# A change to a kernel

A Trainium2 kernel in Tile. Each change is traced through the code before it is run; then its result is given, and at the end why.

## The inputs

From the reference program:

~~~python
D_MODEL = 1024
BATCH = 1
SEQ = 1024
DEPTH = 1
HEAD_DIM = 64
D_ATTN = D_MODEL // 2
D_RWKV = D_MODEL - D_ATTN
D_MIX = D_ATTN + D_RWKV
N_ATTN_HEADS = D_ATTN // HEAD_DIM
N_RWKV_HEADS = D_RWKV // HEAD_DIM
DILATED_BRANCHES = ((128, 1), (512, 4), (2048, 16))
Q_BLOCK = 128
LORA_DECAY = 32
LORA_AAA = 32
LORA_MV = 32
LORA_GATE = 96
D_FF = 4 * D_MODEL
NORM_EPS = 1e-6
GN_EPS = 64e-5
N_SHIFT = 3 * D_RWKV + LORA_DECAY + LORA_AAA + LORA_GATE
N_COLS_FIRST = 3 * D_ATTN + N_SHIFT
N_COLS_REST = N_COLS_FIRST + LORA_MV
kernel_name = "hybrid_dilated_attn_rwkv7_sandwich"
_drawn_inputs = setup_inputs
def setup_inputs(seed: int = 0) -> dict:
    key = jax.random.key(seed)
    ks = iter(jax.random.split(key, 40))
    f32 = jnp.float32
    nrm = lambda shape, scale: jax.random.normal(next(ks), shape, f32) * scale
    gain = lambda shape: 1.0 + nrm(shape, 0.05)
    L1 = DEPTH - 1
    return {
        "x": nrm((BATCH, SEQ, D_MODEL), 1.0),
        "norm_mix_pre": gain((DEPTH, D_MODEL)),
        "norm_mix_post": gain((DEPTH, D_MODEL)),
        "norm_ffn_pre": gain((DEPTH, D_MODEL)),
        "norm_ffn_post": gain((DEPTH, D_MODEL)),
        "w_in_first": nrm((D_MODEL, N_COLS_FIRST), D_MODEL ** -0.5),
        "w_in_rest": nrm((L1, D_MODEL, N_COLS_REST), D_MODEL ** -0.5),
        "mu_shift": jax.random.uniform(next(ks), (DEPTH, N_SHIFT), f32),
        "mu_shift_mv": jax.random.uniform(next(ks), (L1, LORA_MV), f32),
        "attn_out_gain": gain((DEPTH, D_ATTN)),
        "decay_w0": jax.random.uniform(next(ks), (DEPTH, D_RWKV), f32, -5.0, 0.0),
        "decay_up": nrm((DEPTH, LORA_DECAY, D_RWKV), 0.5 * LORA_DECAY ** -0.5),
        "aaa_a0": nrm((DEPTH, D_RWKV), 0.1),
        "aaa_up": nrm((DEPTH, LORA_AAA, D_RWKV), 0.5 * LORA_AAA ** -0.5),
        "mv_v0": nrm((L1, D_RWKV), 0.5),
        "mv_up": nrm((L1, LORA_MV, D_RWKV), 0.5 * LORA_MV ** -0.5),
        "gate_up": nrm((DEPTH, LORA_GATE, D_RWKV), LORA_GATE ** -0.5),
        "k_k": 0.85 + nrm((DEPTH, D_RWKV), 0.1),
        "k_a": 1.0 + nrm((DEPTH, D_RWKV), 0.1),
        "r_k": nrm((DEPTH, N_RWKV_HEADS, HEAD_DIM), 0.1),
        "gn_w": gain((DEPTH, D_RWKV)),
        "gn_b": nrm((DEPTH, D_RWKV), 0.02),
        "w_out": nrm((DEPTH, D_MIX, D_MODEL), D_MIX ** -0.5),
        "w_ffn_up": nrm((DEPTH, D_MODEL, D_FF), D_MODEL ** -0.5),
        "w_ffn_down": nrm((DEPTH, D_FF, D_MODEL), D_FF ** -0.5),
    }
def setup_inputs(seed=0):
    import zlib
    import numpy as np
    out = dict(_drawn_inputs(seed))
    spreads = {}
    factors = {'decay_up': 5.252, 'aaa_a0': 3.836, 'gn_w': 3.302, 'gn_b': 8.0}
    for name, (base, spread) in spreads.items():
        noise = np.random.default_rng([zlib.crc32(name.encode()), seed]).standard_normal(out[name].shape)
        drawn = base * np.exp(spread * noise) if base else spread * noise
        out[name] = __import__('jax').numpy.asarray(drawn.astype(out[name].dtype))
    for name, factor in factors.items():
        out[name] = (out[name] * factor).astype(out[name].dtype)
    return out
~~~

## The kernel

This version passes the check below. Parts that the changes do not touch are left out, as marked.

~~~python
import math
import numpy as np
import concourse.bass as bass
import concourse.tile as tile
from concourse import mybir
F32 = mybir.dt.float32
F32R = mybir.dt.float32r
I32 = mybir.dt.int32
AF = mybir.ActivationFunctionType
OP = mybir.AluOpType
AX = mybir.AxisListType
PSUM = bass.MemoryType.PSUM
DRAM = bass.MemoryType.DRAM
P = 128
S = 1024
D = 1024
KB = D // P
NH = 8
DH = 64
CH = 64
DFF = 4 * D
NORM_EPS = 1e-6
GN_EPS = 64e-5
MAGIC = 0x5F3759DF
DECAY = 0.5 * math.exp(-0.5)
NEG = 1e30
XG = (0, 1, 0, 1, 1, 0, 1, 0)
PRI = (300, 600, 3500, 2500)
PC_GPRE, PC_GFFN, PC_GATT, PC_MU, PC_MUL = 0, 8, 16, 20, 32
PC_W0, PC_A0, PC_KK, PC_KA, PC_RK, PC_N = 34, 38, 42, 46, 50, 54
CC_ID, CC_CENT, CC_BONE, CC_MASK, CC_MK32, CC_N = 0, 128, 256, 258, 450, 514
def hybrid_kernel(tc, x, par, cst, strip, win, wup_lora, gup, gnwb, grow, wout, wup, wdown, out, dbg=None, upto=9):
    nc = tc.nc
    PE, V, A, G = nc.tensor, nc.vector, nc.scalar, nc.gpsimd
    dbg = dbg or {}
    def mm(o, lhsT, rhs, start=True, stop=True):
        return PE.matmul(o, lhsT, rhs, start=start, stop=stop, skip_group_check=True)
    def mm3(o, lh, ll, rh, rl, start, stop):
        mm(o, lh, rh, start, False)
        mm(o, ll, rh, False, False)
        mm(o, lh, rl, False, stop)
    with (
        tc.tile_pool(name="const", bufs=1) as cp,
        tc.tile_pool(name="stage", bufs=2) as stg,
        tc.tile_pool(name="small", bufs=2) as sm,
        tc.tile_pool(name="psum", bufs=2, space=PSUM) as ps,
        tc.tile_pool(name="dram", bufs=1, space=DRAM) as dp,
    ):
        c = cp.tile([P, CC_N], F32, name="cst")
        pr = cp.tile([P, PC_N], F32, name="par")
        ident = c[:, CC_ID:CC_ID + 128]
        cent = c[:, CC_CENT:CC_CENT + 128]
        bone = c[:, CC_BONE:CC_BONE + 2]
        mask = c[:, CC_MASK:CC_MASK + 192].rearrange("p (a t) -> p a t", a=3)
        def rsqrt(y, xin, n, nm, tg=""):
            p = xin.shape[0]
            ti = sm.tile([P, 64], I32, name=f"rsi_{nm}", tag="rsi" + tg)[:p, :n]
            m = sm.tile([P, 64], F32, name=f"rsm_{nm}", tag="rsm" + tg)[:p, :n]
            V.tensor_scalar(ti, xin.bitcast(I32), 1, None, op0=OP.logical_shift_right)
            V.tensor_scalar(y.bitcast(I32), ti, -1, MAGIC, op0=OP.mult, op1=OP.add)
            for _ in range(3):
                V.tensor_tensor(m, y, y, OP.mult)
                V.scalar_tensor_tensor(m, m, -0.5, xin, OP.mult, OP.mult)
                V.scalar_tensor_tensor(y, m, 1.5, y, OP.add, OP.mult)
        eps = cp.tile([P, 1], F32, name="eps")
        V.memset(eps, NORM_EPS)
        eps1 = cp.tile([P, 1], F32, name="eps1")
        A.activation(eps1, eps, AF.Sqrt)
        def rstd1(y, ssum, nm):
            sq_, v_, m = (sm.tile([P, 1], F32, name=f"r1{c_}_{nm}", tag="r1" + c_, bufs=4) for c_ in "svm")
            A.activation(sq_, ssum, AF.Sqrt, scale=1.0 / D, bias=eps)
            V.tensor_scalar(v_, ssum, -0.5 / D, -0.5 * NORM_EPS, op0=OP.mult, op1=OP.add)
            V.reciprocal(y, sq_)
            V.tensor_tensor(m, y, y, OP.mult)
            V.tensor_tensor(m, m, v_, OP.mult)
            V.scalar_tensor_tensor(y, m, 1.5, y, OP.add, OP.mult)
        r_d = dp.tile([S, 512], F32, name="r_d")
        a_d = dp.tile([S, 512], F32, name="a_d")
        g_d = dp.tile([S, 512], F32, name="g_d")
        x_d = dp.tile([S, D], F32, name="x_d")
        t_d = dp.tile([2, 512, S], F32, name="t_d")
        zs_d = dp.tile([24, P, S], F32, name="zs_d")
        n_d = [dp.tile([16, 4160], F32, name=f"n_d{i}") for i in range(3)]
        z_d = [dp.tile([16, 4160], F32, name=f"z_d{i}") for i in range(3)]
        left = tc.tile_pool(name="hT", bufs=1)
        hpool = left.__enter__()
        hT = hpool.tile([P, 2, KB, S], F32R, name="hT", tag="big")
        ev_ctx = tc.tile_pool(name="ev", bufs=2)
        evp = ev_ctx.__enter__()
        def gcopy(dst, src):
            G.tensor_scalar(dst, src, 1.0, 0.0, op0=OP.mult, op1=OP.add)
        def load_w(src, nm):
            raw = stg.tile([P, KB, P], F32, name=f"wr_{nm}", tag="wr")
            nc.sync.dma_start(raw, src)
            hi = stg.tile([P, KB, P], F32R, name=f"wh_{nm}", tag="wh")
            lo = stg.tile([P, KB, P], F32R, name=f"wl_{nm}", tag="wl")
            A.activation(hi, raw, AF.Copy)
            return raw, hi, lo
        wslab = lambda i: win[i].rearrange("p (k m) -> p k m", k=KB)
        def proj_mm(nm, hf, hi, lo):
            pz = ps.tile([P, 512], F32, name=f"z_{nm}_{hf}", tag="z")
            ts = slice(hf * 512, hf * 512 + 512)
            for k in range(KB):
                mm3(pz, hi[:, k, :], lo[:, k, :], hT[:, 0, k, ts], hT[:, 1, k, ts], k == 0, k == KB - 1)
            return pz
        def proj(nm, blk, evac):
            raw, hi, lo = load_w(wslab(blk), nm)
            G.tensor_tensor(lo, raw, hi.bitcast(F32), OP.subtract)
            for hf in range(2):
                evac(hf, proj_mm(nm, hf, hi, lo))
        l0_ctx = tc.tile_pool(name="lora0", bufs=1, side="right")
        l0 = l0_ctx.__enter__()
        mu1 = cp.tile([P, 14], F32, name="mu1")
        zl = l0.tile([P, S], F32, name="zl")
        z2 = l0.tile([32, S + 1], F32, name="z2")
        with tc.tile_pool(name="xin", bufs=1, side="right") as xp:
            ss = cp.tile([P, 8], F32, name="ss0")
            rstd = cp.tile([P, 8], F32, name="rstd0")
            gpre = xp.tile([P, D], F32, name="gpre")
            xs = {}
            def load_x(t):
                xs[t] = xp.tile([P, D], F32, name=f"x{t}")
                nc.sync.dma_start(xs[t], x[t * P:(t + 1) * P, :])
            def norm_x(t):
                xt, tt = xs[t], slice(t * P, (t + 1) * P)
                sq = xp.tile([P, D], mybir.dt.bfloat16, name=f"xsq{t}", tag="sq")
                A.activation(sq, xt, AF.Square, accum_out=ss[:, t:t + 1])
                if XG[t]:
                    xg = xp.tile([P, D], F32, name=f"xg{t}", tag="xg", bufs=2)
                    G.tensor_tensor(xg, xt, gpre, OP.mult)
                rstd1(rstd[:, t:t + 1], ss[:, t:t + 1], f"x{t}")
                if XG[t]:
                    V.tensor_scalar(xt, xg, rstd[:, t:t + 1], None, op0=OP.mult)
                else:
                    V.scalar_tensor_tensor(xt, xt, rstd[:, t:t + 1], gpre, OP.mult, OP.mult)
                for q in range(2):
                    tag = ("w", "w") if t % 2 == 0 else ("a", "b")
                    pt = ps.tile([P, 4, P], F32, name=f"xT{t}_{q}", tag=tag[q], bufs=2 if tag[q] == "w" else 1)
                    for b in range(4):
# ... lines 140 to 144 left out
            def shift_evac(dst, pz, hf, mu, mu_1, carry):
                o = hf * 512
                A.activation(dst[:, o:o + 512], pz, AF.Copy, scale=mu_1)
                if hf == 0:
                    V.tensor_scalar(carry, pz[:, 511:512], mu, None, op0=OP.mult)
                else:
                    V.tensor_tensor(dst[:, o:o + 1], dst[:, o:o + 1], carry, OP.add)
                V.scalar_tensor_tensor(dst[:, o + 1:o + 512], pz[:, 0:511], mu, dst[:, o + 1:o + 512], OP.mult, OP.add)
# ... lines 153 to 168 left out
            cl = sm.tile([P, 1], F32, name="carl", tag="carry")
            V.memset(z2[:, 0:1], 0.0)
            def low1(hf):
                shift_evac(zl, proj_mm("L1", hf, hi1, lo1), hf, pr[:, PC_MUL:PC_MUL + 1], mu1[:, 12:13], cl)
            def low2(hf):
                pz = ps.tile([P, 512], F32, name=f"z_L2_{hf}", tag="z")
                ts = slice(hf * 512, hf * 512 + 512)
                for k in range(KB):
                    for q in range(2):
                        mm(pz, hi2[:, k, :], hT[:, q, k, ts], k == 0 and q == 0, k == KB - 1 and q == 1)
                zt = xp.tile([32, 512], F32, name=f"zt{hf}", tag="zt")
                A.activation(zt, pz[32:64, :], AF.Copy)
                V.tensor_tensor(z2[:, 1 + hf * 512:513 + hf * 512], pz[0:32, :], zt, OP.add)
# ... lines 182 to 189 left out
            scanm = l0.tile([P, S], F32, name="scanm")
            G.memset(scanm, 1.0)
            G.memset(scanm[:, 0:S:64], 0.0)
            lur = l0.tile([P, 2, 512], F32, name="lur")
            for r in range(4):
                nc.sync.dma_start(lur[32 * r:32 * r + 32], wup_lora)
            luh = l0.tile([P, 2, 512], F32R, name="luh")
            LU = l0.tile([P, 2, 512], F32R, name="LU")
            gr = l0.tile([P, 512], F32, name="gr")
# ... lines 199 to 201 left out
            gh = l0.tile([P, 512], F32R, name="gh")
            gl = l0.tile([P, 512], F32R, name="gl")
# ... lines 204 to 208 left out
            zero = l0.tile([P, 520], F32, name="zero")
# ... lines 210 to 213 left out
            TW = l0.tile([P, S], F32R, name="TW")
            TA = l0.tile([P, S], F32R, name="TA")
            th = l0.tile([32, S], F32, name="th")
            xa0 = l0.tile([32, S], F32, name="xa0")
# ... lines 218 to 225 left out
        w0h = cp.tile([P, 8], F32, name="w0h")
        V.tensor_scalar(w0h, pr[:, PC_W0:PC_W0 + 8], 0.5, None, op0=OP.mult)
        ka2 = cp.tile([P, 8], F32, name="ka2")
        V.tensor_scalar(ka2[:, 0:4], pr[:, PC_KA:PC_KA + 4], 0.5, None, op0=OP.mult)
        V.tensor_scalar(ka2[:, 4:8], pr[:, PC_KA:PC_KA + 4], -0.5, 1.0, op0=OP.mult, op1=OP.add)
        mk32 = cp.tile([P, 64], I32, name="mk32")
        V.tensor_copy(mk32, c[:, CC_MK32:CC_MK32 + 64])
        with tc.tile_pool(name="lora", bufs=1, side="right") as lp:
            for b in range(4):
                for q, T_ in ((0, TW), (1, TA)):
                    tl2 = lp.tile([P, S], F32, name=f"tl{b}_{q}", tag="tl2", bufs=2)
                    for hf in range(2):
                        pw = ps.tile([P, 512], F32, name=f"pw_{b}_{q}_{hf}", tag="w")
                        mm(pw, LU[:, q, b * P:(b + 1) * P], T_[:, hf * 512:hf * 512 + 512])
                        A.activation(tl2[:, hf * 512:hf * 512 + 512], pw, AF.Tanh, scale=0.5, bias=w0h[:, 4 * q + b:4 * q + b + 1])
                    if q == 0:
                        G.tensor_scalar(tl2, tl2, 1.0, 1.0, op0=OP.mult, op1=OP.add)
                        cm = lp.tile([P, S], F32, name=f"cm{b}", tag="cm")
# ... lines 244 to 246 left out
            sg = lp.tile([P, S], F32, name="sg")
            V.memset(sg[32:64], 0.0)
            V.tensor_scalar(sg[0:32], z2[:, 1:], mu1[0:32, 13:14], None, op0=OP.mult)
            V.scalar_tensor_tensor(sg[0:32], z2[:, 0:S], pr[0:32, PC_MUL + 1:PC_MUL + 2], sg[0:32], OP.mult, OP.add)
            A.activation(sg[0:32], sg[0:32], AF.Tanh, scale=0.5)
# ... lines 252 to 254 left out
            sgh = lp.tile([P, S], F32R, name="sgh")
            sgl = lp.tile([P, S], F32R, name="sgl")
            A.activation(sgh, sg, AF.Copy)
            V.tensor_tensor(sgl, sg, sgh.bitcast(F32), OP.subtract)
            for t in range(8):
                pg = ps.tile([P, 512], F32, name=f"g{t}", tag="w")
                tt = slice(t * P, (t + 1) * P)
                mm3(pg, sgh[:, tt], sgl[:, tt], gh, gl, True, True)
                go = lp.tile([P, 512], F32, name=f"go{t}", tag="go", bufs=2)
                A.activation(go, pg, AF.Copy)
                nc.scalar.dma_start(g_d[t * P:(t + 1) * P, :], go)
        l0_ctx.__exit__(None, None, None)
        rk_ctx = tc.tile_pool(name="rwkv", bufs=1, side="right")
        rp = rk_ctx.__enter__()
        def d_full(d, h):
            v = d[h * 8:h * 8 + 8]
            return bass.AP(tensor=v.tensor, offset=v.offset, ap=[[64, 64], [4160, 8], [1, 64]])
        def d_blk(d):
            v = d[0:16]
            return bass.AP(tensor=v.tensor, offset=v.offset, ap=[[1040, 64], [64, 16], [1, 16]])
        NC8 = 8
        NBUF = 2
        own = (slice(0, 64), slice(64, 128))
        def names(B, qt):
            nm = f"{B}_{qt}"
            def t5(name, tag=None, bufs=1):
                return rp.tile([P, 512], F32, name=f"{name}_{nm}", tag=tag or name, bufs=bufs)
            def t8(name, tag=None, bufs=1):
                return rp.tile([P, NC8, 64], F32, name=f"{name}_{nm}", tag=tag or name, bufs=bufs)
            def bank(name, tag, shape=(P, NC8, 64), bufs=1):
                return ps.tile(list(shape), F32, name=f"{name}_{nm}", tag=tag, bufs=bufs)
            return nm, slice(qt * 256, qt * 256 + 256), slice(2 * B * P, 2 * (B + 1) * P), t5, t8, bank
        c3 = lambda ap: ap.rearrange("p (c t) -> p c t", c=NC8)
        fl = lambda ap: ap.rearrange("p a t -> p (a t)")
        two = lambda ap: ap.rearrange("p (a t) -> p a t", a=2)
# ... lines 290 to 292 left out
        def stage_a(B, qt):
            nm, ts, bs, t5, t8, bank = names(B, qt)
            col = lambda base, a: pr[:, base + 2 * B + a:base + 2 * B + a + 1]
            cum, k_, tha, r_ = t5("cum"), t5("kz"), t5("tha"), t5("rz")
            nc.sync.dma_start(two(cum), rows(t_d[0, bs, ts]))
            nc.sync.dma_start(two(k_), slabs(4 + 2 * B, ts))
            nc.sync.dma_start(two(tha), rows(t_d[1, bs, ts]))
            nc.sync.dma_start(two(r_), slabs(2 * B, ts))
            Pt = rp.tile([P, NC8, 65], F32, name=f"P_{nm}", tag="P")
            G.memset(Pt[:, :, 0:1], 1.0)
# ... lines 303 to 305 left out
            Pc = sm.tile([P, NC8], F32, name=f"Pc_{nm}", tag="Pc", bufs=4)
            G.tensor_scalar(Pc, Pt[:, :, 64], 1.0, 0.0, op0=OP.mult, op1=OP.add)
            sq = t5("sq")
            for a, hv in enumerate(halves):
                A.activation(sq[:, hv], k_[:, hv], AF.Square, scale=col(PC_KK, a))
            pst = bank("pst", "a", (P, 512))
            for t in range(4):
                mm(pst[:, 2 * t:2 * t + 2], sq[:, t * P:(t + 1) * P], bone)
            n1 = sm.tile([P, 8], F32, name=f"n1_{nm}", tag="n1")
            n2 = sm.tile([P, 8], F32, name=f"n2_{nm}", tag="n2")
            V.tensor_scalar(n1, pst[:, 0:8], 1e-24, None, op0=OP.max)
            rsqrt(n2, n1, 8, f"kk{nm}", "k")
            nb = t5("nb", "sq")
            V.tensor_copy(nb.rearrange("p (a c) -> p a c", c=64), n2.unsqueeze(2).to_broadcast([P, 8, 64]))
            pn = bank("pn", "a", (P, 512))
            for t in range(4):
                PE.transpose(pn[:, t * P:(t + 1) * P], nb[:, t * P:(t + 1) * P], ident)
            kk = t5("kk")
            for a, hv in enumerate(halves):
                V.scalar_tensor_tensor(kk[:, hv], k_[:, hv], col(PC_KK, a), pn[:, hv], OP.mult, OP.mult)
            AM = rp.tile([P, NC8, 3, 64], F32, name=f"AM_{nm}", tag="AM", bufs=3)
            K3 = rp.tile([P, NC8, 3, 64], F32, name=f"K3_{nm}", tag="K3")
            G.tensor_tensor(AM[:, :, 1, :], c3(r_), Pt[:, :, 1:65], OP.mult)
            V.tensor_tensor(AM[0:64, :, 0, :], c3(kk)[0:64], Pt[0:64, :, 0:64], OP.mult)
            G.tensor_tensor(AM[64:128, :, 2, :], c3(kk)[64:128], Pt[64:128, :, 0:64], OP.mult)
            b2 = t5("b2", "sq")
            V.scalar_tensor_tensor(b2, tha, 1.0, kk, OP.add, OP.mult)
            V.tensor_tensor(K3[0:64, :, 0, :], c3(b2)[0:64], c3(Pi)[0:64], OP.mult)
            V.tensor_tensor(K3[64:128, :, 2, :], c3(b2)[64:128], c3(Pi)[64:128], OP.mult)
# ... lines 335 to 340 left out
            RBK = rp.tile([P, 2, NC8, 64], F32, name=f"RBK_{nm}", tag="RBK", bufs=3)
            N = t8("N", bufs=2)
            mb = lambda i, sl: mask[sl, i:i + 1, :].to_broadcast([sl.stop - sl.start, 4, 64])
            lo, hi, al = own[0], own[1], slice(0, 128)
            for g in range(2):
                cs = slice(4 * g, 4 * g + 4)
                p0, p1 = (ps.tile([P, 4, P], F32, name=f"p{h}_{nm}_{g}", tag="w") for h in range(2))
                for i in range(4):
                    cc = 4 * g + i
                    mm(p0[:, i], fl(K3[lo, cc, 0:2]), fl(AM[lo, cc, 0:2]))
                    mm(p1[:, i], fl(K3[hi, cc, 1:3]), fl(AM[hi, cc, 1:3]))
                V.tensor_tensor(N[lo, cs], p0[lo, :, 0:64], mb(2, lo), OP.mult)
                V.tensor_tensor(N[hi, cs], p1[hi, :, 64:128], mb(2, hi), OP.mult)
# ... lines 354 to 356 left out
                V.tensor_tensor(RBK[:, 1, cs], p1[:, :, 0:64], mb(0, al), OP.mult)
            nd = n_d[(4 * B + qt) % 3]
            for h in range(2):
                nc.sync.dma_start(d_full(nd, h), N[own[h]])
            for a, hv in enumerate(halves):
                V.scalar_tensor_tensor(r_[:, hv], r_[:, hv], col(PC_RK, a), km[:, hv], OP.mult, OP.mult)
            bon = sm.tile([P, 8], F32, name=f"bon_{nm}", tag="bon", bufs=4)
            pb = bank("pb", "a", (P, 512))
            for t in range(4):
                mm(pb[:, 2 * t:2 * t + 2], r_[:, t * P:(t + 1) * P], bone)
            V.tensor_copy(bon, pb[:, 0:8])
            TK = rp.tile([P, 2, NC8, 64], F32, name=f"TK_{nm}", tag="TK", bufs=3)
            for h in range(2):
                pt = bank(f"ptk{h}", "a")
                for cc in range(NC8):
                    PE.transpose(pt[:, cc], fl(K3[own[h], cc, h:h + 2]), ident[own[h], own[h]])
                A.activation(TK[:, h], pt, AF.Copy)
            return dict(AM=AM, RBK=RBK, N=N, TK=TK, bon=bon, Pc=Pc)
        def stage_b(B, qt, st):
            nm, ts, bs, t5, t8, bank = names(B, qt)
            N = st["N"]
            nd, zd = n_d[(4 * B + qt) % 3], z_d[(4 * B + qt) % 3]
            Gt = rp.tile([64, 16, 16], F32, name=f"G_{nm}", tag="G", bufs=2)
            nc.sync.dma_start(Gt, d_blk(nd))
            Zt = rp.tile([64, 16, 16], F32, name=f"Zt_{nm}", tag="Zt")
# ... lines 382 to 385 left out
            tmp = rp.tile([64, 256], F32, name=f"tmp_{nm}", tag="tmp")
            for i in range(13, -1, -1):
                nj, nk = 14 - i, 15 - i
                t = tmp[:, :nj * nk].rearrange("p (j k) -> p j k", j=nj)
                V.tensor_tensor(t, Gt[:, i, i + 1:].unsqueeze(1).to_broadcast([64, nj, nk]),
                                Zt[:, i + 1:, i + 2:].rearrange("p k j -> p j k"), OP.mult)
                V.tensor_reduce(Zt[:, i, i + 2:], t, axis=AX.X, op=OP.add)
            nc.sync.dma_start(d_blk(zd), Zt)
            Z = t8("Z", bufs=2)
            for h in range(2):
                nc.sync.dma_start(Z[own[h]], d_full(zd, h))
            X, W = t8("X"), t8("W")
            V.transpose(fl(X), fl(Z))
            pu = bank("qu1", "b")
            for cc in range(NC8):
                for h in (0, 64):
                    mm(pu[h:h + 64, cc], N[h:h + 64, cc], X[h:h + 64, cc])
            A.activation(W, pu, AF.Copy)
            pu = bank("qu2", "b")
            for cc in range(NC8):
                for h in (0, 64):
                    mm(pu[h:h + 64, cc], W[h:h + 64, cc], Z[h:h + 64, cc])
            V.copy_predicated(Z, mk32.unsqueeze(1).to_broadcast([P, NC8, 64]), pu)
            V.transpose(fl(X), fl(Z))
            pu = bank("qu3", "b", (P, NC8, 32))
            for cc in range(NC8):
                for h in (0, 64):
                    mm(pu[h + 32:h + 64, cc], N[h:h + 32, cc, 32:64], X[h:h + 32, cc, 0:32])
            for h in (0, 64):
                A.activation(W[h + 32:h + 64, :, 0:32], pu[h + 32:h + 64], AF.Copy)
            pu = bank("qu4", "b", (P, NC8, 32))
            for cc in range(NC8):
                for h in (0, 64):
                    mm(pu[h:h + 32, cc], W[h + 32:h + 64, cc, 0:32], Z[h + 32:h + 64, cc, 32:64])
            for h in (0, 64):
                A.activation(Z[h:h + 32, :, 32:64], pu[h:h + 32], AF.Copy)
            st["Z"] = Z
        def stage_c(B, qt, st, prev):
            nm, ts, bs, t5, t8, bank = names(B, qt)
            AM, RBK, TK, Z, bon, Pc = (st[k] for k in ("AM", "RBK", "TK", "Z", "bon", "Pc"))
            v_ = t5("vz")
            nc.sync.dma_start(two(v_), slabs(8 + 2 * B, ts))
            HV = rp.tile([P, 2, NC8, 64], F32, name=f"HV_{nm}", tag="HV")
            VU = rp.tile([P, 2, NC8, 64], F32, name=f"VU_{nm}", tag="VU")
            pv = bank("pv", "y", (P, 4, 2, 64))
            for t in range(4):
                PE.transpose(fl(pv[:, t]), v_[:, t * P:(t + 1) * P], ident)
            mv = sm.tile([P, 4, 2], F32, name=f"mv_{nm}", tag="mv")
            V.tensor_reduce(fl(mv), pv.rearrange("p t h c -> p (t h) c"), axis=AX.X, op=OP.add)
            V.tensor_scalar(fl(mv), fl(mv), 1.0 / DH, None, op0=OP.mult)
            bv = rp.tile([P, 2, 2 * P], F32, name=f"bv_{nm}", tag="bv")
            for a in range(2):
                V.tensor_tensor(bv[:, :, a * P:(a + 1) * P].rearrange("p t (h c) -> p t h c", h=2), pv[:, 2 * a:2 * a + 2],
                                bon[:, 4 * a:4 * a + 4].rearrange("p (t h) -> p t h", h=2).unsqueeze(3).to_broadcast([P, 2, 2, 64]), OP.mult)
            for q in range(2):
                for h in range(2):
                    V.tensor_tensor(HV[own[1 - h], h, q::2, :], pv[own[q], :, h, :],
                                    mv[own[q], :, h:h + 1].to_broadcast([64, 4, 64]), OP.subtract)
            A.activation(VU[64:128, 0], HV[64:128, 0], AF.Copy)
            A.activation(VU[0:64, 1], HV[0:64, 1], AF.Copy)
            for h in range(2):
                if prev is None:
                    G.memset(HV[own[h], h, 0:8:4, :], 0.0)
                else:
                    A.activation(HV[own[h], h, 0:8:4, :], prev[own[h]], AF.Copy)
            nxt = rp.tile([P, 2, 64], F32, name=f"Hn_{nm}", tag="Hn", bufs=2) if qt < 3 else None
            for ci in range(4):
                pc = ps.tile([P, 3, 2, 64], F32, name=f"pc_{nm}_{ci}", tag="c", bufs=1)
                cs = [(a, h, 4 * a + ci) for a in range(2) for h in range(2)]
                for a, h, cc in cs:
                    mm(pc[own[h], 0, a], AM[:, cc, 2 * h, :], HV[:, h, cc, :])
                Rt = sm.tile([P, 2, 64], F32, name=f"R_{nm}_{ci}", tag="R")
                A.activation(Rt, pc[:, 0], AF.Copy)
                for a, h, cc in cs:
                    lastmm = mm(pc[own[h], 1, a], Z[own[h], cc], Rt[own[h], a])
                V.tensor_scalar(VU[own[0], 0, ci:8:4, :], pc[own[0], 1], -0.5, None, op0=OP.mult)
                A.activation(VU[own[1], 1, ci:8:4, :], pc[own[1], 1], AF.Copy, scale=-0.5)
                if ci == 3 and qt == 3:
                    break
                for a, h, cc in cs:
                    mm(pc[own[h], 2, a], TK[:, h, cc, :], VU[:, h, cc, :])
                HP = sm.tile([P, 2, 64], F32, name=f"HP_{nm}_{ci}", tag="HP")
                for a, h, cc in cs:
                    hs = own[h]
                    A.activation(HP[hs, a], HV[hs, h, cc, :], AF.Copy, scale=Pc[hs, cc:cc + 1])
                    dst = nxt[hs, a] if ci == 3 else HV[hs, h, cc + 1, :]
                    V.scalar_tensor_tensor(dst, pc[hs, 2, a], Pc[hs, cc:cc + 1], HP[hs, a], OP.mult, OP.add)
            py = [ps.tile([P, 4, 64], F32, name=f"py{h}_{nm}", tag="w") for h in range(2)]
            with tc.issue_after(lastmm.ins):
                for cc in range(NC8):
                    o = own[cc % 2]
                    for h in range(2):
                        mm(py[h][o, cc // 2], RBK[:, h, cc, :], VU[:, h, cc, :], True, False)
                        mm(py[h][o, cc // 2], AM[own[h], cc, 1, :], HV[own[h], h, cc, :], False, True)
            ysq = rp.tile([P, 2, 4, 64], F32, name=f"ysq_{nm}", tag="ysq")
            for h in range(2):
                A.activation(ysq[:, h], py[h], AF.Square)
            vr = sm.tile([P, 8], F32, name=f"vr_{nm}", tag="vr")
            rs = sm.tile([P, 8], F32, name=f"rs_{nm}", tag="rs")
            V.tensor_reduce(vr, ysq.rearrange("p h t c -> p (h t) c"), axis=AX.X, op=OP.add)
            V.tensor_scalar(vr, vr, 1.0 / DH, GN_EPS, op0=OP.mult, op1=OP.add)
            rsqrt(rs, vr, 8, f"gn{nm}", "g")
            yo = rp.tile([P, 2, 2 * P], F32, name=f"yo_{nm}", tag="yo")
            for h in range(2):
                V.tensor_tensor(yo.rearrange("p t (a c) -> p a t c", a=2)[:, :, :, own[h]], py[h].rearrange("p (a t) c -> p a t c", a=2),
                                rs[:, 4 * h:4 * h + 4].rearrange("p (a t) -> p a t", a=2).unsqueeze(3).to_broadcast([P, 2, 2, 64]), OP.mult)
            gg = rp.tile([P, 2, 2 * P], F32, name=f"gg_{nm}", tag="gg")
            nc.sync.dma_start(gg, g_d[ts, bs].rearrange("(t p) c -> p t c", p=P))
            gn = rp.tile([P, 2, 2 * P], F32, name=f"gn_{nm}", tag="gn")
            for q in range(2):
                nc.sync.dma_start(gn[:, q], gnwb[q:q + 1, bs].to_broadcast([P, 2 * P]))
            G.tensor_tensor(yo, yo, gn[:, 0].unsqueeze(1).to_broadcast([P, 2, 2 * P]), OP.mult)
            G.tensor_tensor(bv, bv, gn[:, 1].unsqueeze(1).to_broadcast([P, 2, 2 * P]), OP.add)
            V.tensor_tensor(yo, yo, bv, OP.add)
            G.tensor_tensor(yo, yo, gg, OP.mult)
            nc.sync.dma_start(r_d[ts, bs].rearrange("(t p) c -> p t c", p=P), yo)
            return nxt
        def proj_spill(nm, i, shift):
            last = [None]
            def ev(hf, pz):
                zt_ = evp.tile([P, 512], F32, name=f"ev_{nm}_{hf}", tag="ev", bufs=3)
                if shift:
                    zb = evp.tile([P, 513], F32, name=f"eb_{nm}_{hf}", tag="eb")
                    if hf == 0:
                        G.memset(zb[:, 0:1], 0.0)
                    else:
                        gcopy(zb[:, 0:1], last[0][:, 512:513])
                    last[0] = zb
                    A.activation(zb[:, 1:513], pz, AF.Copy, scale=pr[:, PC_MU + i:PC_MU + i + 1])
                    A.activation(zt_, pz, AF.Copy, scale=mu1[:, i:i + 1])
                    G.tensor_tensor(zt_, zt_, zb[:, 0:512], OP.add)
                else:
                    A.activation(zt_, pz, AF.Copy)
                nc.sync.dma_start(zs_d[i, :, hf * 512:hf * 512 + 512], zt_)
            proj(nm, 2 + i, ev)
        inproj = [(f"{n}{b}", 4 * j + b, True) for B in range(2) for j, n in ((1, "k"), (0, "r"), (2, "v")) for b in (2 * B, 2 * B + 1)]
        inproj += [(f"{n}{p}", 12 + 4 * j + p, False) for p in range(4) for j, n in ((0, "aq"), (1, "ak"), (2, "av"))]
        units = [(B, qt) for B in range(2) for qt in range(4)]
        state, H = {}, None
        for u in inproj[:4]:
            proj_spill(*u)
        for n in range(10):
# ... lines 528 to 533 left out
            if 0 <= n - 2 < 8:
                with tc.high_priority(offset=PRI[2]):
                    H = stage_c(*units[n - 2], state.pop(n - 2), H)
            for u in inproj[3 * n + 4:min(3 * n + 7, 18)]:
                proj_spill(*u)
        rk_ctx.__exit__(None, None, None)
        ev_ctx.__exit__(None, None, None)
        ev_ctx = tc.tile_pool(name="ev2", bufs=2)
        evp = ev_ctx.__enter__()
        w2_ctx = tc.tile_pool(name="w2", bufs=4, side="right")
        w2p = w2_ctx.__enter__()
        at_ctx = tc.tile_pool(name="attn", bufs=2, side="right")
        ap_ = at_ctx.__enter__()
        stripT = ap_.tile([P, S], F32, name="stripT", bufs=1)
        nc.sync.dma_start(stripT, strip)
        def attn_pair(p):
            QS, KH, KL = [], [], []
            for h in range(2):
                qr = ap_.tile([P, S], F32, name=f"qr{p}_{h}", tag="raw")
                for d in range(2):
                    nc.sync.dma_start(qr[own[d]], zs_d[12 + p, h * 64:h * 64 + 64, :])
                qs = ap_.tile([P, S], F32R, name=f"qs{p}_{h}", tag="qs")
# ... lines 556 to 558 left out
            for h in range(2):
                kr = ap_.tile([P, S], F32, name=f"kr{p}_{h}", tag="raw")
                for d in range(2):
                    nc.sync.dma_start(kr[own[d]], zs_d[16 + p, h * 64:h * 64 + 64, :])
                kh = ap_.tile([P, S], F32R, name=f"kh{p}_{h}", tag="kh")
                kl = ap_.tile([P, S], F32R, name=f"kl{p}_{h}", tag="kl")
# ... lines 565 to 568 left out
            vT = ap_.tile([P, S], F32, name=f"vT{p}", tag="raw")
            nc.sync.dma_start(vT, zs_d[20 + p])
            Vt = ap_.tile([P, 8, P], F32, name=f"Vt{p}", tag="Vt", bufs=1)
            for q in range(2):
                pt = ps.tile([P, 4, P], F32, name=f"vt{p}_{q}", tag="y", bufs=1)
# ... lines 574 to 576 left out
            den = sm.tile([P, 8, 2], F32, name=f"den{p}", tag="den")
            rden = sm.tile([P, 8, 2], F32, name=f"rden{p}", tag="rden")
            for qg in range(2):
                po = ps.tile([P, 4, P], F32, name=f"po{p}_{qg}", tag="b", bufs=1)
                for ii in range(4):
# ... lines 582 to 584 left out
                    for h in range(2):
                        Sx = ap_.tile([P, S], F32, name=f"S{p}_{i}_{h}", tag="Sx", bufs=3)
                        mn = sm.tile([P, 2], F32, name=f"mn{p}_{i}_{h}", tag="mn", bufs=4)
                        nbk = 1 if w <= 512 else 2
                        for k in range(nbk):
                            lo, hi = 512 * k, min(w, 512 * k + 512)
                            pS = ps.tile([P, 512], F32, name=f"pS{p}_{i}_{h}_{k}", tag="w")
# ... lines 592 to 599 left out
                        PT = ap_.tile([P, 8, P], F32, name=f"PT{p}_{i}_{h}", tag="PT", bufs=3)
                        for k in range(nbk):
                            nb_ = min(4, i + 1 - 4 * k)
                            pt = ps.tile([P, 4, P], F32, name=f"pT{p}_{i}_{h}_{k}", tag="ac"[k], bufs=1)
# ... lines 604 to 613 left out
                oT = ap_.tile([P, 4, P], F32, name=f"oT{p}_{qg}", tag="oT", bufs=1)
                A.activation(oT, po, AF.Copy)
                pt = ps.tile([P, 4, P], F32, name=f"pot{p}_{qg}", tag="y", bufs=1)
# ... lines 617 to 619 left out
                ao = ap_.tile([P, 4, 2, 64], F32, name=f"ao{p}_{qg}", tag="ao", bufs=1)
# ... lines 621 to 624 left out
        WO = {}
        def load_wo(k, pool, tag):
            raw = stg.tile([P, D], F32, name=f"wo{k}", tag="wr")
            nc.sync.dma_start(raw, wout[k * P:(k + 1) * P, :])
            w = WO[k] = pool.tile([P, 2, D], F32R, name=f"WO{k}", tag=tag, bufs=4)
            if k < 4:
                ga = pr[:, PC_GATT + k:PC_GATT + k + 1]
                A.activation(w[:, 0], raw, AF.Copy, scale=ga)
                V.scalar_tensor_tensor(w[:, 1], raw, ga, w[:, 0].bitcast(F32), OP.mult, OP.subtract)
            else:
                A.activation(w[:, 0], raw, AF.Copy)
                G.tensor_tensor(w[:, 1], raw, w[:, 0].bitcast(F32), OP.subtract)
# ... lines 637 to 649 left out
        mix_ctx = tc.tile_pool(name="mix", bufs=2)
# ... lines 651 to 653 left out
        gpM = mp.tile([P, D], F32, name="gpM", bufs=1)
        nc.sync.dma_start(gpM, grow[1:2, :].to_broadcast([P, D]))
        gF = mp.tile([P, D], F32, name="gF", bufs=1)
        nc.sync.dma_start(gF, grow[2:3, :].to_broadcast([P, D]))
        BF = mybir.dt.bfloat16
        sa = cp.tile([P, 2, 8], F32, name="sa")
        def half_t(t, m, g, tag):
            pt = ps.tile([P, 4, P], F32, name=f"mxt{g}{t}", tag=tag, bufs=2 if tag in "zw" else 1)
            for j in range(4):
                PE.transpose(pt[:, j], m[:, j * P:(j + 1) * P], ident)
            mx = stg.tile([P, 2, 4, P], F32R, name=f"mx{g}{t}", tag="wh" if g == "r" else "wl")
            A.activation(mx[:, 0], pt, AF.Copy)
            V.tensor_tensor(mx[:, 1], pt, mx[:, 0].bitcast(F32), OP.subtract)
            return mx
        def half_r(t, tag):
            m = w2p.tile([P, 512], F32, name=f"mr{t}", tag="mr", bufs=1)
            nc.sync.dma_start(m, r_d[t * P:(t + 1) * P, :])
            return half_t(t, m, "r", tag)
        def half_a(t, tag):
            m = mp.tile([P, 512], F32, name=f"ma{t}", tag="ma")
            nc.sync.dma_start(m, a_d[t * P:(t + 1) * P, :])
            ja = mp.tile([P, 512], BF, name=f"ja{t}", tag="ja", bufs=1)
            s_ = sa[:, 0, t:t + 1]
            A.activation(ja, m, AF.Square, accum_out=s_)
            V.tensor_scalar(s_, s_, 1.0 / 512, NORM_EPS, op0=OP.mult, op1=OP.add)
            rsqrt(sa[:, 1, t:t + 1], s_, 1, f"a{t}", "wa")
            V.tensor_scalar(m, m, sa[:, 1, t:t + 1], None, op0=OP.mult)
            return half_t(t, m, "a", tag)
        def half_mm(t, pm, mx, k0, first, last):
            for n in range(2):
                ns = slice(n * 512, n * 512 + 512)
                for k in range(4):
                    w = WO[k0 + k]
                    mm3(pm[n], mx[:, 0, k], mx[:, 1, k], w[:, 0, ns], w[:, 1, ns], first and k == 0, last and k == 3)
        def mix_x1(t, pm, y=None):
            tt = slice(t * P, (t + 1) * P)
            xt = mp.tile([P, D], F32, name=f"xr{t}", tag="xr", bufs=1)
            nc.sync.dma_start(xt, x[tt, :])
            st = sm.tile([P, 8], F32, name=f"st{t}", tag="st", bufs=4)
            jm = mp.tile([P, D], BF, name=f"jm{t}", tag="jm", bufs=1)
            if y is None:
                y = mp.tile([P, D], F32, name=f"y{t}", tag="y")
# ... lines 696 to 707 left out
            E = V if t == 7 else G
            E.tensor_tensor(y, y, xt, OP.add)
            nc.sync.dma_start(x_d[tt, :], y)
            jh = mp.tile([P, D], BF, name=f"jh{t}", tag="jh", bufs=1)
            A.activation(jh, y, AF.Square, accum_out=st[:, 5:6])
            rstd1(st[:, 6:7], st[:, 5:6], f"h{t}")
            yg = mp.tile([P, D], F32, name=f"yg{t}", tag="yg")
# ... lines 715 to 717 left out
        def mix_h2(t, yg):
            tt = slice(t * P, (t + 1) * P)
            for q in range(2):
                pt = ps.tile([P, 4, P], F32, name=f"h2t{t}_{q}", tag="cy"[q], bufs=1)
                for j in range(4):
                    PE.transpose(pt[:, j], yg[:, (4 * q + j) * P:(4 * q + j + 1) * P], ident)
                A.activation(h2T[:, 0, 4 * q:4 * q + 4, tt], pt, AF.Copy)
                V.tensor_tensor(h2T[:, 1, 4 * q:4 * q + 4, tt], pt, h2T[:, 0, 4 * q:4 * q + 4, tt].bitcast(F32), OP.subtract)
        def pm_new(t, tags):
            return [ps.tile([P, 512], F32, name=f"pm{t}_{n}", tag=tags[n], bufs=2 if tags[n] in "zw" else 1) for n in range(2)]
# ... lines 728 to 730 left out
        for t in range(2):
            pr_ = pm_new(t, "zz")
            half_mm(t, pr_, rx.pop(t), 4, True, True)
            part[t] = mp.tile([P, D], F32, name=f"y{t}", tag="y")
# ... lines 735 to 743 left out
        h2_ctx = tc.tile_pool(name="h2", bufs=1, side="right")
        h2p = h2_ctx.__enter__()
        h2T = h2p.tile([P, 2, KB, S], F32R, name="h2T")
# ... lines 747 to 762 left out
        def up_w(cb):
            raw, hi, lo = load_w(wup[cb].rearrange("p (k m) -> p k m", k=KB), f"up{cb}")
            V.tensor_tensor(lo, raw, hi.bitcast(F32), OP.subtract)
            return hi, lo
        def up_mm(cb, hf, hi, lo):
            ts = slice(hf * 512, hf * 512 + 512)
            pz = ps.tile([P, 512], F32, name=f"pu{cb}_{hf}", tag="z")
            for k in range(KB):
                mm3(pz, hi[:, k, :], lo[:, k, :], h2T[:, 0, k, ts], h2T[:, 1, k, ts], k == 0, k == KB - 1)
            return pz
# ... lines 773 to 780 left out
        BL = [2] * 14 + [4]
        NFB = len(BL)
        with tc.tile_pool(name="ffn", bufs=1) as fp:
            acc = fp.tile([P, 8, D], F32, name="acc")
            gpF = fp.tile([P, D], F32, name="gpF")
            nc.sync.dma_start(gpF, grow[3:4, :].to_broadcast([P, D]))
            for fb in range(NFB):
                FB = BL[fb]
                us, ws = [], []
                for j in range(FB):
                    cb = sum(BL[:fb]) + j
                    hi, lo = early[cb] if cb in early else up_w(cb)
                    u = fp.tile([P, 2, S], F32R, name=f"u{cb}", tag="u", bufs=4)
                    for hf in range(2):
                        ts = slice(hf * 512, hf * 512 + 512)
                        pz = early[cb, hf] if (cb, hf) in early else up_mm(cb, hf, hi, lo)
                        r1 = fp.tile([P, 512], F32, name=f"r{cb}_{hf}", tag="r", bufs=2)
                        A.activation(r1, pz, AF.Relu)
                        u1 = r1
                        V.scalar_tensor_tensor(u1, pz, 0.0, r1, OP.max, OP.mult)
                        A.activation(u[:, 0, ts], u1, AF.Copy)
                        V.tensor_tensor(u[:, 1, ts], u1, u[:, 0, ts].bitcast(F32), OP.subtract)
                    us.append(u)
                    wr = stg.tile([P, D], F32, name=f"wd{cb}", tag="wr")
                    nc.sync.dma_start(wr, wdown[cb * P:(cb + 1) * P, :])
                    w2 = w2p.tile([P, 2, D], F32R, name=f"w2{cb}", tag="w2", bufs=4)
# ... lines 807 to 809 left out
                for t in range(8):
                    tt = slice(t * P, (t + 1) * P)
                    for n in range(2):
                        ns = slice(n * 512, n * 512 + 512)
                        pd = ps.tile([P, 512], F32, name=f"pd{fb}_{t}_{n}", tag="wabcy"[(2 * t + n) % 5], bufs=2 if (2 * t + n) % 5 == 0 else 1)
                        for j in range(FB):
                            mm3(pd, us[j][:, 0, tt], us[j][:, 1, tt], ws[j][:, 0, ns], ws[j][:, 1, ns], j == 0, j == FB - 1)
                        if fb == 0:
                            V.tensor_copy(acc[:, t, ns], pd)
                        else:
                            V.tensor_tensor(acc[:, t, ns], acc[:, t, ns], pd, OP.add)
                        if fb == NFB - 1:
                            if n == 0:
                                xt = stg.tile([P, D], F32, name=f"xf{t}", tag="wr")
                                nc.sync.dma_start(xt, x_d[tt, :])
                                st = sm.tile([P, 8], F32, name=f"sf{t}", tag="st", bufs=4)
                            jk = fp.tile([P, 512], mybir.dt.bfloat16, name=f"jf{t}", tag="jf", bufs=1)
                            A.activation(jk, acc[:, t, ns], AF.Square, accum_out=st[:, n:n + 1])
                            V.tensor_tensor(acc[:, t, ns], acc[:, t, ns], gpF[:, ns], OP.mult)
                    if fb == NFB - 1:
                        V.tensor_tensor(st[:, 2:3], st[:, 0:1], st[:, 1:2], OP.add)
                        rstd1(st[:, 3:4], st[:, 2:3], f"f{t}")
                        for n in range(2):
                            ns = slice(n * 512, n * 512 + 512)
                            V.scalar_tensor_tensor(xt[:, ns], acc[:, t, ns], st[:, 3:4], xt[:, ns], OP.mult, OP.add)
                            nc.sync.dma_start(out[tt, ns], xt[:, ns])
        h2_ctx.__exit__(None, None, None)
        w2_ctx.__exit__(None, None, None)
def host_layout(inp):
    f = lambda n: np.asarray(inp[n])
    t = {}
    t["x"] = f("x")[0]
    par = np.zeros((P, PC_N), np.float32)
    cb = lambda v: v.reshape(-1, P).T
    par[:, PC_GPRE:PC_GPRE + 8] = cb(f("norm_mix_pre")[0])
# ... lines 845 to 855 left out
    t["par"] = par
    cst = np.zeros((P, CC_N), np.float32)
    cst[:, CC_ID:CC_ID + 128] = np.eye(P)
    blk = np.kron(np.eye(2), np.ones((64, 64)))
    cst[:, CC_CENT:CC_CENT + 128] = np.eye(P) - blk / 64.0
    cst[:, CC_BONE:CC_BONE + 2] = np.kron(np.eye(2), np.ones((64, 1)))
    s_, t_ = np.meshgrid(np.arange(64), np.arange(64), indexing="ij")
    m3 = np.stack([(s_ <= t_) * 1.0, (s_ < t_) * 1.0, (s_ < t_) * -0.5], 1)
    cst[:, CC_MASK:CC_MASK + 192] = np.tile(m3, (2, 1, 1)).reshape(P, 192)
    m32 = np.zeros((64, 64))
    m32[0:16, 16:32] = 1
    m32[32:48, 48:64] = 1
    cst[:, CC_MK32:CC_MK32 + 64] = np.tile(m32, (2, 1))
    d = np.arange(P)[:, None] + 896 - np.arange(1024)[None, :]
    cnt = ((d >= 0) & (d <= 128)) * 1.0 + ((d >= 0) & (d <= 512) & (d % 4 == 0)) + ((d >= 0) & (d % 16 == 0))
    t["strip"] = np.where(cnt > 0, -np.log(np.maximum(cnt, 1)), NEG).astype(np.float32)
    t["cst"] = cst
    w = f("w_in_first")
    tile_w = lambda m: m.reshape(KB, P, -1, P).transpose(2, 1, 0, 3).reshape(-1, P, KB * P)
    blocks = [tile_w(w[:, 3072:3200]), tile_w(np.tile(w[:, 3200:3232], (1, 4))), tile_w(w[:, 1536:3072]), tile_w(w[:, :1536])]
    t["win"] = np.ascontiguousarray(np.concatenate(blocks, 0))
    t["wup_lora"] = np.ascontiguousarray(np.stack([f("decay_up")[0], f("aaa_up")[0]], 1))
    t["gup"] = f("gate_up")[0]
    t["gnwb"] = np.concatenate([f("gn_w"), f("gn_b")], 0)
    t["grow"] = np.concatenate([f("norm_mix_pre"), f("norm_mix_post"), f("norm_ffn_pre"), f("norm_ffn_post")], 0)
    t["wout"] = f("w_out")[0]
    t["wup"] = np.ascontiguousarray(tile_w(f("w_ffn_up")[0]))
    t["wdown"] = f("w_ffn_down")[0]
    return t
_INS = ["x", "par", "cst", "strip", "win", "wup_lora", "gup", "gnwb", "grow", "wout", "wup", "wdown"]
def kernel(**inputs):
# ... lines 887 to 891 left out
    for name in _INS:
        a = np.ascontiguousarray(t[name])
        arrays[f"in_{name}_dram"] = a
        args.append(nc.dram_tensor(f"in_{name}_dram", a.shape, mybir.dt.from_np(a.dtype), kind="ExternalInput").ap())
    args.append(nc.dram_tensor("out_0_dram", (S, D), F32, kind="ExternalOutput").ap())
# ... lines 897 to 901 left out
~~~

## The check

Each version is built for the chip and then run in the instruction-level simulator with its race detector on. The run must end, and the outputs must be finite and agree with the reference within bounds. A version can fail by a data race, a semaphore race, a deadlock, NaN or inf, wrong values, a read of memory that it has not written, or a refusal by the build. The simulator fills memory that was never written with NaN and refuses most reads of bytes that still belong to an earlier tile. Tile gives a tile its slot at its first write; tiles of one tag take their slots in the order in which the code first writes them, while other ready work may be reordered; a deadlock over slots is found when the kernel is built. The race detector takes semaphore waits and drains, with what follows from them, as order. Queue order serves between TensorE's matmuls and transposes, except in the row-tile case below; on another engine it does not order a compute instruction's write after an earlier compute instruction's read, whatever the distance. It also counts as data races, when nothing orders them, two engines on one PSUM bank and 32-partition quadrant, reads included; two matmuls from different row tiles of one tiling mode into one bank and quadrant; and two Pool instructions in which different Q7 cores both read or both write the same 16 partitions, the cores being counted from each operand's start partition. A wait on an engine's compute instruction covers its earlier compute instructions. Most reads of SBUF or PSUM bytes last written under another tensor's name are refused, padding included.

## Change 1, to the kernel above

~~~diff
--- before.py
+++ after.py
@@ -28,7 +28,7 @@
 PRI = (300, 600, 3500, 2500)
 PC_GPRE, PC_GFFN, PC_GATT, PC_MU, PC_MUL = 0, 8, 16, 20, 32
 PC_W0, PC_A0, PC_KK, PC_KA, PC_RK, PC_N = 34, 38, 42, 46, 50, 54
-CC_ID, CC_CENT, CC_BONE, CC_MASK, CC_MK32, CC_N = 0, 128, 256, 258, 450, 514
+CC_ID, CC_SEL, CC_BONE, CC_MASK, CC_MK32, CC_N = 0, 128, 256, 288, 480, 544
 def hybrid_kernel(tc, x, par, cst, strip, win, wup_lora, gup, gnwb, grow, wout, wup, wdown, out, dbg=None, upto=9):
     nc = tc.nc
     PE, V, A, G = nc.tensor, nc.vector, nc.scalar, nc.gpsimd
@@ -49,13 +49,15 @@
         c = cp.tile([P, CC_N], F32, name="cst")
         pr = cp.tile([P, PC_N], F32, name="par")
         ident = c[:, CC_ID:CC_ID + 128]
-        cent = c[:, CC_CENT:CC_CENT + 128]
-        bone = c[:, CC_BONE:CC_BONE + 2]
+        sel = c[:, CC_SEL:CC_SEL + 128]
+        bone = c[:, CC_BONE:CC_BONE + 32]
         mask = c[:, CC_MASK:CC_MASK + 192].rearrange("p (a t) -> p a t", a=3)
         def rsqrt(y, xin, n, nm, tg=""):
             p = xin.shape[0]
             ti = sm.tile([P, 64], I32, name=f"rsi_{nm}", tag="rsi" + tg)[:p, :n]
             m = sm.tile([P, 64], F32, name=f"rsm_{nm}", tag="rsm" + tg)[:p, :n]
+            rsqrt_(y, xin, ti, m)
+        def rsqrt_(y, xin, ti, m):
             V.tensor_scalar(ti, xin.bitcast(I32), 1, None, op0=OP.logical_shift_right)
             V.tensor_scalar(y.bitcast(I32), ti, -1, MAGIC, op0=OP.mult, op1=OP.add)
             for _ in range(3):
@@ -308,18 +310,15 @@
             sq = t5("sq")
             for a, hv in enumerate(halves):
                 A.activation(sq[:, hv], k_[:, hv], AF.Square, scale=col(PC_KK, a))
-            pst = bank("pst", "a", (P, 512))
+            pst = bank("pst", "a", (P, P))
             for t in range(4):
-                mm(pst[:, 2 * t:2 * t + 2], sq[:, t * P:(t + 1) * P], bone)
-            n1 = sm.tile([P, 8], F32, name=f"n1_{nm}", tag="n1")
-            n2 = sm.tile([P, 8], F32, name=f"n2_{nm}", tag="n2")
-            V.tensor_scalar(n1, pst[:, 0:8], 1e-24, None, op0=OP.max)
-            rsqrt(n2, n1, 8, f"kk{nm}", "k")
-            nb = t5("nb", "sq")
-            V.tensor_copy(nb.rearrange("p (a c) -> p a c", c=64), n2.unsqueeze(2).to_broadcast([P, 8, 64]))
+                mm(pst[32 * t:32 * t + 32], bone, sq[:, t * P:(t + 1) * P])
+            n1, n2, ni, nm_ = (rp.tile([P, P], I32 if q == "i" else F32, name=f"n{q}_{nm}", tag=f"n{q}") for q in "12im")
+            V.tensor_scalar(n1, pst, 1e-24, None, op0=OP.max)
+            rsqrt_(n2, n1, ni, nm_)
             pn = bank("pn", "a", (P, 512))
             for t in range(4):
-                PE.transpose(pn[:, t * P:(t + 1) * P], nb[:, t * P:(t + 1) * P], ident)
+                mm(pn[:, t * P:(t + 1) * P], sel[32 * t:32 * t + 32], n2[32 * t:32 * t + 32])
             kk = t5("kk")
             for a, hv in enumerate(halves):
                 V.scalar_tensor_tensor(kk[:, hv], k_[:, hv], col(PC_KK, a), pn[:, hv], OP.mult, OP.mult)
@@ -360,11 +359,13 @@
                 nc.sync.dma_start(d_full(nd, h), N[own[h]])
             for a, hv in enumerate(halves):
                 V.scalar_tensor_tensor(r_[:, hv], r_[:, hv], col(PC_RK, a), km[:, hv], OP.mult, OP.mult)
-            bon = sm.tile([P, 8], F32, name=f"bon_{nm}", tag="bon", bufs=4)
-            pb = bank("pb", "a", (P, 512))
+            bon = sm.tile([P, 4, 2], F32, name=f"bon_{nm}", tag="bon", bufs=4)
+            pb = bank("pb", "a", (P, 2, P))
             for t in range(4):
-                mm(pb[:, 2 * t:2 * t + 2], r_[:, t * P:(t + 1) * P], bone)
-            V.tensor_copy(bon, pb[:, 0:8])
+                mm(pb[32 * t:32 * t + 32, 0], bone, r_[:, t * P:(t + 1) * P])
+            A.activation(r_[:, 0:P], pb[:, 0], AF.Copy)
+            PE.transpose(pb[:, 1], r_[:, 0:P], ident)
+            V.tensor_copy(bon, pb[:, 1].rearrange("p (t j) -> p t j", t=4)[:, :, 0:2])
             TK = rp.tile([P, 2, NC8, 64], F32, name=f"TK_{nm}", tag="TK", bufs=3)
             for h in range(2):
                 pt = bank(f"ptk{h}", "a")
@@ -436,7 +437,7 @@
             bv = rp.tile([P, 2, 2 * P], F32, name=f"bv_{nm}", tag="bv")
             for a in range(2):
                 V.tensor_tensor(bv[:, :, a * P:(a + 1) * P].rearrange("p t (h c) -> p t h c", h=2), pv[:, 2 * a:2 * a + 2],
-                                bon[:, 4 * a:4 * a + 4].rearrange("p (t h) -> p t h", h=2).unsqueeze(3).to_broadcast([P, 2, 2, 64]), OP.mult)
+                                bon[:, 2 * a:2 * a + 2].unsqueeze(3).to_broadcast([P, 2, 2, 64]), OP.mult)
             for q in range(2):
                 for h in range(2):
                     V.tensor_tensor(HV[own[1 - h], h, q::2, :], pv[own[q], :, h, :],
@@ -448,7 +449,7 @@
                     G.memset(HV[own[h], h, 0:8:4, :], 0.0)
                 else:
                     A.activation(HV[own[h], h, 0:8:4, :], prev[own[h]], AF.Copy)
-            nxt = rp.tile([P, 2, 64], F32, name=f"Hn_{nm}", tag="Hn", bufs=2) if qt < 3 else None
+            nxt = rp.tile([P, 2, 64], F32, name=f"Hn_{nm}", tag="Hn") if qt < 3 else None
             for ci in range(4):
                 pc = ps.tile([P, 3, 2, 64], F32, name=f"pc_{nm}_{ci}", tag="c", bufs=1)
                 cs = [(a, h, 4 * a + ci) for a in range(2) for h in range(2)]
@@ -477,7 +478,7 @@
                     for h in range(2):
                         mm(py[h][o, cc // 2], RBK[:, h, cc, :], VU[:, h, cc, :], True, False)
                         mm(py[h][o, cc // 2], AM[own[h], cc, 1, :], HV[own[h], h, cc, :], False, True)
-            ysq = rp.tile([P, 2, 4, 64], F32, name=f"ysq_{nm}", tag="ysq")
+            ysq = rp.tile([P, 2, 4, 64], F32, name=f"ysq_{nm}", tag="yo")
             for h in range(2):
                 A.activation(ysq[:, h], py[h], AF.Square)
             vr = sm.tile([P, 8], F32, name=f"vr_{nm}", tag="vr")
@@ -856,9 +857,10 @@
     t["par"] = par
     cst = np.zeros((P, CC_N), np.float32)
     cst[:, CC_ID:CC_ID + 128] = np.eye(P)
-    blk = np.kron(np.eye(2), np.ones((64, 64)))
-    cst[:, CC_CENT:CC_CENT + 128] = np.eye(P) - blk / 64.0
-    cst[:, CC_BONE:CC_BONE + 2] = np.kron(np.eye(2), np.ones((64, 1)))
+    heads = np.kron(np.eye(2), np.ones((64, 1)))
+    for r in range(4):
+        cst[32 * r:32 * r + 2, CC_SEL:CC_SEL + 128] = heads.T
+    cst[:, CC_BONE:CC_BONE + 32] = np.tile(heads, (1, 16))
     s_, t_ = np.meshgrid(np.arange(64), np.arange(64), indexing="ij")
     m3 = np.stack([(s_ <= t_) * 1.0, (s_ < t_) * 1.0, (s_ < t_) * -0.5], 1)
     cst[:, CC_MASK:CC_MASK + 192] = np.tile(m3, (2, 1, 1)).reshape(P, 192)
~~~

### Trace

1. The hunks in order.
- Constants: `CC_CENT` becomes `CC_SEL` (128..255), `bone` widens to 32 columns (256..287), mask 288..479, mk32 480..543, `CC_N` 544.
- Views: `sel` [128,128] and `bone` [128,32]; `rsqrt` is split, and `rsqrt_` takes its scratch tiles as arguments.
- stage_a norm: `pst` [128,128] on PSUM tag "a", four matmuls with `bone` stationary; new `rp` tiles with tags n1, n2, ni, nm; `nb` is removed; four transposes into `pn` become four matmuls on 32-partition slices.
- stage_a bonus: `bon` [128,4,2]; `pb` [128,2,128] on tag "a"; a ScalarE copy into `r_[:, 0:P]`, one transpose, one VectorE copy.
- stage_c: the `bon` view; `nxt` loses `bufs=2`; `ysq` moves to tag "yo".
- Host: fills `sel` and the tiled `bone`, drops `cent`.

2. Does the constant layout add up? 256+32=288, 288+192=480, 480+64=544=`CC_N`. Device and host use the same names. `cst[32r:32r+2, sel] = heads.T` has shape [2,128]; the other rows stay at the `np.zeros` value. `np.tile(heads,(1,16))` is [128,32], and column j marks head j%2. No printed line uses `cent`. Parts of attn_pair, host_layout, hybrid_kernel's own body, kernel, mix_x1, norm_x, stage_a and stage_b are left out and are not guessed at.

3. The `pst` matmuls: `mm(pst[32 * t:32 * t + 32], bone, sq[:, t * P:(t + 1) * P])`. K=128, M=32, N=128.
- t=0 writes partitions 0..31, t=1 32..63, t=2 64..95, t=3 96..127, each on columns 0..127 (512 B of one bank).
- Both operands start at SBUF partition 0, so the row position is 0 for all four and the column tile is 32t. The Trainium skill, "TensorE: Matmul & The Clock Gate", allows start positions 0/32/64/96, the column taken from the output's first partition.
- Does one `start=True` clear another's bits? The clear covers only the quadrant written, and each matmul is its own group.
- All 128 partitions × 128 columns are written before `V.tensor_scalar(n1, pst, 1e-24, ...)` reads them. Value: pst[32t+j, tok] is the sum of squares of head j%2 for token tok of block t.

4. `rsqrt_(n2, n1, ni, nm_)`. The generator over "12im" yields n1, n2, ni (I32), nm_, each [128,128] with its own tag and one slot. `ti` is written first from `n1`, then `y` from `ti`, then `m` from `y`, so every read follows a write under the same name. All two-input operands start at partition 0. The `max` with 1e-24 keeps the input positive, so all 128 rows of `n2` are finite and the zero rows of `sel` contribute 0, not NaN. For small callers, `rsqrt_` is defined before `rsqrt` is first called. Growth in `rp` is 4×512 B, against savings of 512 B (Hn) and 2048 B (ysq); `cst` grows by 120 B, and `sm` loses n1, n2, rsik and rsmk. No space question arises.

5. The `pn` matmuls: `mm(pn[:, t * P:(t + 1) * P], sel[32 * t:32 * t + 32], n2[32 * t:32 * t + 32])`. K=32, M=128, N=128.

| t | operand partitions | row tile | output columns | bytes | quadrants |
|---|---|---|---|---|---|
| 0 | 0..31 | 0 | 0..127 | 0..511 | 0..3 |
| 1 | 32..63 | 32 | 128..255 | 512..1023 | 0..3 |
| 2 | 64..95 | 64 | 256..383 | 1024..1535 | 0..3 |
| 3 | 96..127 | 96 | 384..511 | 1536..2047 | 0..3 |

Values: pn[m, 128t+tok] = n2[32t + head(m), tok], which is the factor `kk` needs, so the arithmetic holds.

6. Do these four share a bank and quadrant from different row tiles? `pn = bank("pn", "a", (P, 512))` is 512 fp32, exactly one 2 KiB bank. Each matmul writes all 128 partitions. All four have the same tile size (32 rows × 128 columns), so one tiling mode, with four different row positions. The Trainium skill, "PSUM — Partial Sum Buffer", states that different row tiles may not access one bank at the same time, that software must synchronise them, and that disjoint columns of the bank still collide.

7. Is there an order between them? The four are issued back to back on TensorE. Each waits on the last write of `n2` and on the release of `pst`, whose slot `pn` takes over. Those waits are met at t=0 and place nothing between t=0 and t=1. The outputs are disjoint column ranges, so no data dependency links them, and no instruction of another engine sits between them. These two TensorE instructions get queue order only, and the check does not accept queue order across row tiles of one tiling mode in one bank and quadrant. The removed transposes read `nb` and `ident` from partition 0 over all 128 rows, one row position, which is why queue order served before. The passing code keeps its own row tiles apart by bank or quadrant: `p0`/`p1` for `lo`/`hi`, `ptk{h}` per h, `pu[h:h + 64]` on separate quadrants. The new loop does neither. The pair t=0, t=1 in unit (B=0, qt=0) is an unordered conflict on bank "a", repeated in all eight units.

8. The bonus path. The `pb[32t:32t+32, 0]` matmuls are column tiles at row 0, as in step 3. `A.activation(r_[:, 0:P], pb[:, 0], AF.Copy)` overwrites `r_` after its TensorE reader at t=0, and it reads the output of all four matmuls, a cross-engine dependency that carries a wait. `PE.transpose(pb[:, 1], r_[:, 0:P], ident)` waits for that copy through `r_`, so ScalarE has left the bank. `V.tensor_copy` waits for the transpose. pb[tok, 1, 32t+j] viewed as (t j) with j in 0:2 gives bon[tok, t, h], which is old column 2t+h. `bon[:, 2a:2a+2]` is [128,2,2] and equals old columns 4a..4a+3. The path is ordered and the values match.

9. `nxt` with the pool default `bufs=1`: can its first write wait for its own predecessor in a cycle? `prev` is read only by `A.activation(HV[own[h], h, 0:8:4, :], prev[own[h]], AF.Copy)`, before the `ci` loop. `nxt` is first written at ci=3, which depends on `HV` and therefore on those copies. At qt=3 `nxt` is None, so unit (1,0) has `prev` None and the slot was freed in unit (0,3). One slot suffices.

10. `ysq` on tag "yo", one slot, both 2048 B. `ysq` is last read by `V.tensor_reduce(vr, ...)`. `yo` is first written after `rs`, which follows from `vr`, so the slot is free by then. The next unit's `ysq` waits for the store of `yo` to `r_d`, and that store needs only `py`, `gg`, `gn` and `bv` of the earlier unit. The new `py` tiles take the two "w" slots only after the earlier ones are released by the `yo` writes. No cycle forms, and both halves of `ysq` are written under its name before the reduce.

11. Weighing. Steps 2 to 4 and 8 to 10 close on printed lines. The operand positions in steps 3 and 5 are among those allowed, so a refusal at build is the lesser possibility. The fault of steps 6 and 7 holds on every schedule and is met in the first stage_a, before any output exists. The forecast is a data race reported between the `pn` matmuls from different row tiles in one PSUM bank.

Verdict before the run: it fails with a data race (chance of passing: 5 in 100).

### Result

The version failed with a data race.

~~~text
PsumBankConflict: PSUM bank conflict (core 0): PE WRITE(pn_0_0_971) and the earlier PE WRITE(pn_0_0_971) both use PSUM bank 2, partitions 0-31, and nothing orders them: the earlier instruction is PE instruction #377 and engine PE is only synchronized with PE instructions through #360. PSUM collision: two Tensor Engine matmuls from different row tiles (stationary operands at SBUF partitions 0 and 32, tiling mode 32x128) write the same PSUM bank quadrant (partitions 0-127 and 0-127) without ordering. The PE array runs different row tiles of one tiling mode concurrently; on trn2 this is NRT error 1004 (PSUM_COLLISION) at 4 or more fp32 columns per matmul and silently wrong sums at 1-2 columns.
Prior Instruction I-972 :  PE Matmult wait:S[DVE_49]>=107 out=[dt.float32@pn_0_0_971_set:[[512, 128], [1, 128]]] in=[dt.float32@n2_0_0_956_set:[[128, 32], [1, 128]], dt.float32@cst_69_set+128:[[544, 32], [1, 128]]] start_tensor_calc=True stop_tensor_calc=True tile_size=(32, 128) tile_position=(0, 0) 
Current Instruction I-973 :  PE Matmult out=[dt.float32@pn_0_0_971_set+128:[[512, 128], [1, 128]]] in=[dt.float32@n2_0_0_956_set+4096:[[128, 32], [1, 128]], dt.float32@cst_69_set+17536:[[544, 32], [1, 128]]] start_tensor_calc=True stop_tensor_calc=True tile_size=(32, 128) tile_position=(32, 0) 
~~~

## Trying a fix

Steps 6 and 7 found this fault: I-972 and I-973 are the t=0 and t=1 matmuls into `pn_0_0_971`, bank 2, with `n2` and `sel` at partitions 0 and 32. All four need one row position, supplied here by a zero-padded K=128 operand.

~~~diff
--- before.py
+++ after.py
@@ -317,7 +317,11 @@
             V.tensor_scalar(n1, pst, 1e-24, None, op0=OP.max)
             rsqrt_(n2, n1, ni, nm_)
+            nb = t5("nb", "sq")
+            V.memset(nb, 0.0)
+            for t in range(4):
+                V.tensor_copy(nb[32 * t:32 * t + 32, t * P:(t + 1) * P], n2[32 * t:32 * t + 32])
             pn = bank("pn", "a", (P, 512))
             for t in range(4):
-                mm(pn[:, t * P:(t + 1) * P], sel[32 * t:32 * t + 32], n2[32 * t:32 * t + 32])
+                mm(pn[:, t * P:(t + 1) * P], sel, nb[:, t * P:(t + 1) * P])
             kk = t5("kk")
             for a, hv in enumerate(halves):
~~~

Each matmul now spans all 128 rows at row position 0, so queue order serves. Outside quadrant t, column block t of `nb` is zero, so `sel` picks only row 32t+head(m). `nb` takes the one "sq" slot between `sq` and `b2`, as before the change, adding no space. The `memset` and copies are ordered by Tile. The remaining risk is a hidden fault in the bonus path or left-out lines, judged small. Chance of passing: 90 in 100.

The patched version passed the check.

The run confirms that one row position shared by all four matmuls closes the conflict and that the padded `nb` gives right values; the patched version was not run on a chip. The fault is cured, with no added order between the matmuls. It gives up the removal of `nb` and adds a `memset` and four copies per unit. "All four need one row position" is too strong: separate PSUM banks or waits would also serve.

## Why change 1 failed

The Trainium skill, "PSUM — Partial Sum Buffer", and the check's own rule decide it: different row tiles of one tiling mode may not write one bank and quadrant at once, and software must order them. Before the change, the transposes read `nb` and `ident` over all 128 partitions, so queue order served.

By that page a chip would be harmed too: error 1004 at 4 or more fp32 columns, and these write 128 (not run).

The trace in hindsight. Steps 5 to 7 decided it.

Step 7 overstates one side remark: "keeps its own row tiles apart by bank or quadrant". The two matmuls into `py[1][o, cc // 2]` use stationary operands from partitions 0 and 64 on the same quadrants; they differ in K, 128 against 64, so in tiling mode. Its example `ptk{h}` is also wrong: `bank(f"ptk{h}", "a")` has `bufs=1`, so both tiles take the one slot of tag "a" in turn, and the second's transposes are ordered by the wait for the release after `A.activation(TK[:, h], pt, AF.Copy)`, not by a separate bank.

Step 2 checked `cent` on printed lines only. The build accepted the 32-partition positions, which settles the doubt in step 11. The patched version keeps the code of steps 3, 4 and 8 to 10 and passed, so no fault that the check reports lay hidden there.

To carry over. When a change makes matmuls take their operands from different 32-partition slices, list each one's row position, bank and quadrants. Where different row tiles of one tiling mode would write one bank and quadrant, give them separate banks or separate quadrants, put a wait between them, or bring them to one row position, as full 128-row operands do; disjoint columns do not help.
